# Final-norm output stage: the last normalisation and scaling divided anew between ScalarE and VectorE, with new semaphores for the output stores

A Trainium2 kernel in raw Bass, reviewed for correctness before it was run.

## The reference

~~~python
import math
import jax, jax.numpy as jnp
from jax import lax
import numpy as np
D_MODEL = 1024
BATCH = 1
SEQ = 256
DEPTH = 1
N_MIXERS = 3
N_HEADS = 16
HEAD_DIM = D_MODEL // N_HEADS
D_FF = 4 * D_MODEL
NORM_EPS = 1e-6
REL_BUCKETS = 32
REL_MAX_DIST = 128
MOBA_BLOCK = 256
MOBA_TOPK = 3
MOBA_Q_CHUNK = 16
A_IN_COLS = 3 * N_HEADS * HEAD_DIM
SWA_WINDOW = 128
SWA_BLOCK = 128
SWA_KV_HEADS = 2
SWA_GROUP = N_HEADS // SWA_KV_HEADS
B_IN_COLS = (N_HEADS + 2 * SWA_KV_HEADS) * HEAD_DIM
DSA_KV_RANK = D_MODEL // 4
DSA_IDX_HEADS = 8
DSA_IDX_DIM = 64
DSA_TOPK_MAX = 256
DSA_Q_CHUNK = 128
C_SPLITS = [N_HEADS * HEAD_DIM, DSA_KV_RANK, DSA_IDX_HEADS * DSA_IDX_DIM, DSA_IDX_DIM, DSA_IDX_HEADS]
C_IN_COLS = sum(C_SPLITS)
N_A = len(range(0, DEPTH, N_MIXERS))
N_B = len(range(1, DEPTH, N_MIXERS))
N_C = len(range(2, DEPTH, N_MIXERS))
kernel_name = "hybrid_moba_swa_dsa_trunk"
def rmsnorm(x, g):
    xf = x.astype(jnp.float32)
    y = xf * lax.rsqrt(jnp.mean(xf * xf, axis=-1, keepdims=True) + NORM_EPS)
    return (y * g.astype(jnp.float32)).astype(x.dtype)
def rel_bucket(dist):
    n = jnp.maximum(dist, 0)
    max_exact = REL_BUCKETS // 2
    nf = jnp.maximum(n, 1).astype(jnp.float32)
    large = max_exact + (jnp.log(nf / max_exact) / math.log(REL_MAX_DIST / max_exact)
                         * (REL_BUCKETS - max_exact)).astype(jnp.int32)
    large = jnp.minimum(large, REL_BUCKETS - 1)
    return jnp.where(n < max_exact, n, large)
def squared_relu_mlp(h, w_up, w_down):
    return jnp.square(jax.nn.relu(h @ w_up)) @ w_down
def moba_attention(h, w_in, w_out, rel_bias):
    B, S, _ = h.shape
    H, dh, BLK, QC = N_HEADS, HEAD_DIM, MOBA_BLOCK, MOBA_Q_CHUNK
    q, k, v = jnp.split(h @ w_in, 3, axis=-1)
    to_heads = lambda t: t.reshape(B, S, H, dh).transpose(0, 2, 1, 3)
    q, k, v = to_heads(q), to_heads(k), to_heads(v)
    nb = -(-S // BLK)
    pad = ((0, 0), (0, 0), (0, nb * BLK - S), (0, 0))
    k, v = jnp.pad(k, pad), jnp.pad(v, pad)
    kb = k.reshape(B, H, nb, BLK, dh)
    vb = v.reshape(B, H, nb, BLK, dh)
    k_mean = jnp.mean(kb, axis=3)
    n_sel = min(MOBA_TOPK, nb)
    scale = dh ** -0.5
    bias_hb = rel_bias.T
    b_idx = jnp.arange(B)[:, None, None, None]
    h_idx = jnp.arange(H)[None, :, None, None]
    blk_ids = jnp.arange(nb)
    j_in = jnp.arange(BLK)
    def chunk(start):
        qc = lax.dynamic_slice_in_dim(q, start, QC, axis=2)
        t = start + jnp.arange(QC)
        qb = start // BLK
        gate = jnp.einsum('bhqd,bhnd->bhqn', qc, k_mean).astype(jnp.float32)
        gate = jnp.where(blk_ids < qb, gate, -jnp.inf)
        _, sel = lax.top_k(gate, n_sel)
        valid = sel < qb
        k_sel = kb[b_idx, h_idx, sel]
        v_sel = vb[b_idx, h_idx, sel]
        s_past = jnp.einsum('bhqd,bhqnkd->bhqnk', qc, k_sel).astype(jnp.float32) * scale
        dist_past = t[:, None, None] - (sel[..., None] * BLK + j_in)
        s_past = s_past + bias_hb[h_idx[..., None], rel_bucket(dist_past)]
        s_past = jnp.where(valid[..., None], s_past, -jnp.inf).reshape(B, H, QC, n_sel * BLK)
        k_own = lax.dynamic_slice_in_dim(k, qb * BLK, BLK, axis=2)
        v_own = lax.dynamic_slice_in_dim(v, qb * BLK, BLK, axis=2)
        s_own = jnp.einsum('bhqd,bhkd->bhqk', qc, k_own).astype(jnp.float32) * scale
        dist_own = t[:, None] - (qb * BLK + j_in)[None, :]
        s_own = s_own + rel_bias[rel_bucket(dist_own)].transpose(2, 0, 1)
        s_own = jnp.where(dist_own >= 0, s_own, -jnp.inf)
        p = jax.nn.softmax(jnp.concatenate([s_past, s_own], axis=-1), axis=-1)
        p_past = p[..., :n_sel * BLK].reshape(B, H, QC, n_sel, BLK).astype(v.dtype)
        p_own = p[..., n_sel * BLK:].astype(v.dtype)
        return (jnp.einsum('bhqnk,bhqnkd->bhqd', p_past, v_sel)
                + jnp.einsum('bhqk,bhkd->bhqd', p_own, v_own))
    o = lax.map(chunk, jnp.arange(S // QC) * QC)
    o = o.transpose(1, 0, 3, 2, 4).reshape(B, S, H * dh)
    return o @ w_out
def swa_sink_attention(h, w_in, sinks, w_out, rel_bias):
    B, S, _ = h.shape
    HKV, G, dh, BLK = SWA_KV_HEADS, SWA_GROUP, HEAD_DIM, SWA_BLOCK
    proj = h @ w_in
    nq = N_HEADS * dh
    q = proj[..., :nq].reshape(B, S, HKV, G, dh)
    k = proj[..., nq:nq + HKV * dh].reshape(B, S, HKV, dh)
    v = proj[..., nq + HKV * dh:].reshape(B, S, HKV, dh)
    nb = S // BLK
    qb = q.reshape(B, nb, BLK, HKV, G, dh)
    pad = ((0, 0), (BLK, 0), (0, 0), (0, 0))
    kp = jnp.pad(k, pad).reshape(B, nb + 1, BLK, HKV, dh)
    vp = jnp.pad(v, pad).reshape(B, nb + 1, BLK, HKV, dh)
    k_band = jnp.concatenate([kp[:, :-1], kp[:, 1:]], axis=2)
    v_band = jnp.concatenate([vp[:, :-1], vp[:, 1:]], axis=2)
    s = jnp.einsum('bnqkgd,bnskd->bnkgqs', qb, k_band).astype(jnp.float32) * dh ** -0.5
    dist = BLK + jnp.arange(BLK)[:, None] - jnp.arange(2 * BLK)[None, :]
    key_pos = jnp.arange(nb)[:, None] * BLK - BLK + jnp.arange(2 * BLK)[None, :]
    mask = ((dist >= 0) & (dist < SWA_WINDOW))[None] & (key_pos >= 0)[:, None, :]
    bias = rel_bias[rel_bucket(dist)].transpose(2, 0, 1).reshape(HKV, G, BLK, 2 * BLK)
    s = jnp.where(mask[None, :, None, None], s + bias, -jnp.inf)
    sink = jnp.broadcast_to(sinks.astype(jnp.float32).reshape(HKV, G)[None, None, :, :, None, None],
                            s.shape[:-1] + (1,))
    p = jax.nn.softmax(jnp.concatenate([s, sink], axis=-1), axis=-1)[..., :-1]
    o = jnp.einsum('bnkgqs,bnskd->bnqkgd', p.astype(v.dtype), v_band)
    return o.reshape(B, S, N_HEADS * dh) @ w_out
def dsa_attention(h, w_in, kv_norm, w_uk, w_uv, w_out, rel_bias):
    B, S, _ = h.shape
    H, dh, HI, dI, QC = N_HEADS, HEAD_DIM, DSA_IDX_HEADS, DSA_IDX_DIM, DSA_Q_CHUNK
    q, c_kv, q_idx, k_idx, w_idx = jnp.split(h @ w_in, list(np.cumsum(C_SPLITS)[:-1]), axis=-1)
    q = q.reshape(B, S, H, dh)
    c = rmsnorm(c_kv, kv_norm)
    q_lat = jnp.einsum('bthd,rhd->bthr', q, w_uk) * dh ** -0.5
    q_idx = q_idx.reshape(B, S, HI, dI)
    w_idx = w_idx * HI ** -0.5
    top_k = min(DSA_TOPK_MAX, S // 4)
    key_pos = jnp.arange(S)
    b_idx = jnp.arange(B)[:, None, None]
    def chunk(start):
        t = start + jnp.arange(QC)
        qi = lax.dynamic_slice_in_dim(q_idx, start, QC, axis=1)
        wi = lax.dynamic_slice_in_dim(w_idx, start, QC, axis=1)
        rel = jax.nn.relu(jnp.einsum('bqhd,bsd->bqhs', qi, k_idx).astype(jnp.float32) * dI ** -0.5)
        score = jnp.einsum('bqh,bqhs->bqs', wi.astype(jnp.float32), rel)
        score = jnp.where(key_pos[None, None, :] <= t[None, :, None], score, -jnp.inf)
        _, sel = lax.top_k(score, top_k)
        valid = sel <= t[None, :, None]
        c_sel = c[b_idx, sel]
        ql = lax.dynamic_slice_in_dim(q_lat, start, QC, axis=1)
        s = jnp.einsum('bqhr,bqkr->bhqk', ql, c_sel).astype(jnp.float32)
        s = s + rel_bias[rel_bucket(t[None, :, None] - sel)].transpose(0, 3, 1, 2)
        s = jnp.where(valid[:, None], s, -jnp.inf)
        p = jax.nn.softmax(s, axis=-1).astype(c.dtype)
        o_lat = jnp.einsum('bhqk,bqkr->bqhr', p, c_sel)
        return jnp.einsum('bqhr,rhd->bqhd', o_lat, w_uv)
    o = lax.map(chunk, jnp.arange(S // QC) * QC)
    o = o.transpose(1, 0, 2, 3, 4).reshape(B, S, H * dh)
    return o @ w_out
def setup_inputs(seed: int = 0) -> dict:
    key = jax.random.key(seed)
    ks = jax.random.split(key, 20)
    nrm = lambda k, shape, fan_in: jax.random.normal(k, shape, jnp.float32) * fan_in ** -0.5
    gain = lambda k, shape: 1.0 + 0.02 * jax.random.normal(k, shape, jnp.float32)
    D, HD = D_MODEL, N_HEADS * HEAD_DIM
    return {
        "x": jax.random.normal(ks[0], (BATCH, SEQ, D), jnp.float32),
        "rel_bias": 0.5 * jax.random.normal(ks[1], (REL_BUCKETS, N_HEADS), jnp.float32),
        "norm_mix": gain(ks[2], (DEPTH, D)),
        "norm_mlp": gain(ks[3], (DEPTH, D)),
        "mlp_up": nrm(ks[4], (DEPTH, D, D_FF), D),
        "mlp_down": nrm(ks[5], (DEPTH, D_FF, D), D_FF),
        "a_w_in": nrm(ks[6], (N_A, D, A_IN_COLS), D),
        "a_w_out": nrm(ks[7], (N_A, HD, D), HD),
        "b_w_in": nrm(ks[8], (N_B, D, B_IN_COLS), D),
        "b_sinks": 0.5 * jax.random.normal(ks[9], (N_B, N_HEADS), jnp.float32),
        "b_w_out": nrm(ks[10], (N_B, HD, D), HD),
        "c_w_in": nrm(ks[11], (N_C, D, C_IN_COLS), D),
        "c_kv_norm": gain(ks[12], (N_C, DSA_KV_RANK)),
        "c_w_uk": nrm(ks[13], (N_C, DSA_KV_RANK, N_HEADS, HEAD_DIM), DSA_KV_RANK),
        "c_w_uv": nrm(ks[14], (N_C, DSA_KV_RANK, N_HEADS, HEAD_DIM), DSA_KV_RANK),
        "c_w_out": nrm(ks[15], (N_C, HD, D), HD),
        "final_norm": gain(ks[16], (D,)),
    }
def reference(x, rel_bias, norm_mix, norm_mlp, mlp_up, mlp_down, a_w_in, a_w_out,
              b_w_in, b_sinks, b_w_out, c_w_in, c_kv_norm, c_w_uk, c_w_uv, c_w_out, final_norm):
    h = x
    for i in range(DEPTH):
        kind, j = i % N_MIXERS, i // N_MIXERS
        y = rmsnorm(h, norm_mix[i])
        if kind == 0:
            y = moba_attention(y, a_w_in[j], a_w_out[j], rel_bias)
        elif kind == 1:
            y = swa_sink_attention(y, b_w_in[j], b_sinks[j], b_w_out[j], rel_bias)
        else:
            y = dsa_attention(y, c_w_in[j], c_kv_norm[j], c_w_uk[j], c_w_uv[j], c_w_out[j], rel_bias)
        h = h + y
        h = h + squared_relu_mlp(rmsnorm(h, norm_mlp[i]), mlp_up[i], mlp_down[i])
    return rmsnorm(h, final_norm)
_drawn_inputs = setup_inputs
def setup_inputs(seed=0):
    import zlib
    import numpy as np
    out = dict(_drawn_inputs(seed))
    spreads = {}
    factors = {'norm_mix': 7.759, 'norm_mlp': 10.056, 'final_norm': 8.176}
    for name, (base, spread) in spreads.items():
        noise = np.random.default_rng([zlib.crc32(name.encode()), seed]).standard_normal(out[name].shape)
        drawn = base * np.exp(spread * noise) if base else spread * noise
        out[name] = __import__('jax').numpy.asarray(drawn.astype(out[name].dtype))
    for name, factor in factors.items():
        out[name] = (out[name] * factor).astype(out[name].dtype)
    return out
~~~

## The kernel before

This version failed with a data race:

~~~text
PsumBankConflict: PSUM bank conflict (core 0): Activation READ(bank0) and the earlier DVE READ(bank0) both use PSUM bank 0, partitions 0-31, and nothing orders them: the earlier instruction is DVE instruction #380 and engine Activation is only synchronized with DVE instructions through #379. Two engines may not access one 2048-byte PSUM bank within the same 32-partition quadrant at the same time, reads included and whether or not their bytes overlap (here partitions 0-127 on DVE and 0-127 on Activation): the bank is one single-ported RAM per partition and the hardware does not arbitrate. On trn2 the NEFF runs to completion and NRT reports TRAINIUM_NC_ERROR_TYPE_PSUM_COLLISION (NRT_EXEC_COMPLETED_WITH_ERR, code 1004), a colliding read can return corrupted data and a colliding Activation or DVE write is mostly dropped; measured for every pairing of a PE write, an Activation read or write and a DVE read or write in one block, clean across quadrants and across banks. Order the two with a semaphore wait, or put them on different banks. (neuron-cc's scheduler fences such pairs, in a pass concourse does not run; Tile serializes the accesses to each PSUM bank.)
[cut]
~~~

Parts that the change does not touch are left out, as marked.

~~~python
from contextlib import ExitStack
import numpy as np
import concourse.bass as bass
from concourse import mybir
F32 = mybir.dt.float32
F32R = mybir.dt.float32r
ALU = mybir.AluOpType
ACT = mybir.ActivationFunctionType
P = 128
D = 1024
T = 256
TB = T // P
KB = D // P
HEADS = 16
DH = D // HEADS
PAIRS = HEADS // 2
F = 4 * D
CW = 256
CHUNKS_IN = D // CW
CHUNKS_OUT = D // CW
CHUNKS_UP = F // CW
CE = D * CW // P
HALF = CE // 2
SLOTS = 4
OUT0 = 3 * CHUNKS_IN
MLP0 = OUT0 + CHUNKS_OUT
WHOLE_MIX = 3
WHOLE = 1
SPLIT0 = 2 * (MLP0 - WHOLE)
PIECES = 4
FILL = 3
YT_FIRST = 5
ROOT = 1.0 / 32
assert ROOT * ROOT * D == 1.0
IN_PARTS = [(0, "v"), (0, "q"), (0, "k")] + [(c, part) for c in range(1, CHUNKS_IN) for part in "qkv"]
PART_BASE = {"q": 0, "k": D, "v": 2 * D}
BUCKETS = 32
MAX_DIST = 128
BV = P + T
EPS = 1e-6
MASKED = 3.0e38
SCALE = DH ** -0.5
HI, LO = 0, 1
def shape_constants():
# ... lines 45 to 47 left out
    bucket = np.where(n < exact, n, np.minimum(large, BUCKETS - 1))
    return {"bucket_onehot": (np.arange(BUCKETS)[:, None] == bucket[None, :]).astype(np.float32)}
def build(nc, x, rel_bias, norm_mix, norm_mlp, mlp_up, mlp_down, w_in, w_out, final_norm,
          bucket_onehot, out):
# ... lines 52 to 57 left out
    bias_dram = nc.dram_tensor("bias_by_distance", [HEADS, BV], F32, kind="Internal").ap()
    with ExitStack() as ctx:
        def sb(name, shape, dt=F32):
            return ctx.enter_context(nc.sbuf_tensor(name, shape, dt))
        def sem(name):
            return ctx.enter_context(nc.semaphore(name))
        h_sb = sb("h_sb", [P, TB, D])
        y_sb = sb("y_sb", [P, TB, D])
        yT = sb("yT", [P, KB, 2, T], F32R)
        raw = sb("raw", [P, SLOTS, CE])
# ... lines 68 to 81 left out
        hT = sb("hT", [P, 2, 2, 2, T], F32R)
        gain = sb("gain", [P, D])
        squares = sb("squares", [P, 2, 512])
        mix_rows = sb("mix_rows", [KB, P])
# ... lines 86 to 92 left out
        rinv = sb("rinv", [P, 4, TB])
        stat = sb("stat", [P, 6, 6])
        SS0, SS1, SS2, PART_VAR, SD, RSTD = range(6)
        MEAN, INV, INV_ROOT = SS2, RSTD, SD
        bank = [ctx.enter_context(nc.psum_tensor(f"bank{i}", [P, 512], F32)) for i in range(8)]
        UNIT = [0, 1]
        FIRST_UNIT = {"q": [0, 1], "k": [4, 5]}
        SCORE = [2, 3, 4, 5]
        VALUES = [6, 7]
        MIX = 2
        BIAS = 3
        IDLE = 7
        ACC = [[0, 1], [2, 3]]
        UP = [4, 5]
        NORM = [[4, 5], [6, 7]]
        SPREAD = [4, 5]
        FIRST = [[4, 4, 6, 6, 5, 5, 5, 5], [6, 6, 6, 6, 7, 7, 7, 7]]
        raw_full = [sem(f"raw_full{i}") for i in range(SLOTS)]
        x_half = [sem(f"x_half{i}") for i in range(2)]
        x_next = sem("x_next")
        ident_made, tables_loaded = sem("ident_made"), sem("tables_loaded")
        mix_loaded, mix_turned, mix_ready = sem("mix_loaded"), sem("mix_turned"), sem("mix_ready")
        gain_next, bias_loaded = sem("gain_next"), sem("bias_loaded")
        bias_summed, bias_vec, bias_stored = sem("bias_summed"), sem("bias_vec"), sem("bias_stored")
        v_piece = [sem(f"v_piece{i}") for i in range(PIECES - 1)]
        q_first, fill_made, yf_done = sem("q_first"), sem("fill_made"), sem("yf_done")
        warm_made, sd_done = sem("warm_made"), sem("sd_done")
        square0_act, eps_made = sem("square0_act"), sem("eps_made")
        spread_done, yn_done, ylo0_pool = sem("spread_done"), sem("yn_done"), sem("ylo0_pool")
        hi_done, lo_done = sem("hi_done"), sem("lo_done")
        ss_early, ss_late, var_done = sem("ss_early"), sem("ss_late"), sem("var_done")
        gained, inv_scaled = sem("gained"), sem("inv_scaled")
        rstd_done, y_done = sem("rstd_done"), sem("y_done")
        yt_done, yhi_done, ylo_done = sem("yt_done"), sem("yhi_done"), sem("ylo_done")
        unit_done, v_ready, part_done, qk_ready = sem("unit_done"), sem("v_ready"), sem("part_done"), sem("qk_ready")
        scores_done, biased, exp_done = sem("scores_done"), sem("biased"), sem("exp_done")
        rinv_done, normed = sem("rinv_done"), sem("normed")
        pt_done, pt_ready = sem("pt_done"), sem("pt_ready")
        pv_done, othi_done, ot_ready = sem("pv_done"), sem("othi_done"), sem("ot_ready")
        mix_done, wout_used, h_done = sem("mix_done"), sem("wout_used"), sem("h_done")
        up_done, upart_done, z_done = sem("up_done"), sem("upart_done"), sem("z_done")
        s_done, hhi_done, hT_ready = sem("s_done"), sem("hhi_done"), sem("hT_ready")
        down_done, mlp_done, seeded = sem("down_done"), sem("mlp_done"), sem("seeded")
        mean_part, mean_done, inv_done = sem("mean_part"), sem("mean_done"), sem("inv_done")
        out_ready, stored = sem("out_ready"), sem("stored")
        block = ctx.enter_context(nc.Block())
        def cols(slot_tensor, slot):
            return slot_tensor[:, slot, :].rearrange("p (k n) -> p k n", k=KB)
        def rows(slot_tensor, slot):
            return slot_tensor[:, slot, :].rearrange("p (k n) -> p k n", k=2)
        def yN(ks, tb):
            return y_sb[:, tb, :].rearrange("p (k n) -> p k n", k=KB)[:, ks, :]
        def unit_of(c, part):
            return 2 * IN_PARTS.index((c, part))
        def unit_bank(c, part, i):
            return bank[FIRST_UNIT[part][i] if c == 0 else UNIT[i]]
        @block.sync
        def _(sp):
            def load(slot, src, split):
                if split is not None:
                    sp.wait_ge(lo_done, split)
                n = CE // src.shape[1]
                nc.sync.dma_start(raw[:, slot, :].rearrange("p (k n) -> p k n", n=n), src
                                  ).then_inc(raw_full[slot], 16)
            for b in range(2):
                own = slice(b * 512, (b + 1) * 512)
                nc.sync.dma_start(h_sb[:, 0, own], x_rows[0][:, own]).then_inc(x_half[b], 16)
            for i in range(PIECES):
                if i == 2:
                    nc.sync.dma_start(h_sb[:, 1, :], x_rows[1]).then_inc(x_next, 16)
                ks = slice(i * KB // PIECES, (i + 1) * KB // PIECES)
                nc.sync.dma_start(cols(raw, 0)[:, ks, :], w_in_v[:, ks, 2 * D:2 * D + CW]
                                  ).then_inc(v_piece[i] if i < PIECES - 1 else raw_full[0], 16)
            nc.sync.dma_start(cols(raw, 1)[:, 0:4, :], w_in_v[:, 0:4, 0:CW]).then_inc(q_first, 16)
            nc.sync.dma_start(cols(raw, 1)[:, 4:8, :], w_in_v[:, 4:8, 0:CW]).then_inc(raw_full[1], 16)
            for t, (c, part) in enumerate(IN_PARTS):
                if t > WHOLE:
                    own = slice(PART_BASE[part] + c * CW, PART_BASE[part] + (c + 1) * CW)
                    if t == SLOTS:
                        sp.wait_ge(unit_done, TB)
                    load(t % SLOTS, w_in_v[:, :, own], 2 * (t - SLOTS - WHOLE) + 2 if t > SLOTS else None)
            for q in range(CHUNKS_OUT):
                load(q, w_out_v[:, 2 * q:2 * q + 2, :], 2 * (OUT0 + q - SLOTS - WHOLE) + 2)
            with sp.Fori(0, CHUNKS_UP // 2) as i:
                for r in range(2):
                    load(2 * r, up_v[:, :, bass.ds(i * 2 * CW + r * CW, CW)], 8 * i + SPLIT0 - 6 + 4 * r)
                    load(2 * r + 1, down_v[:, bass.ds(i * 4 + 2 * r, 2), :], 8 * i + SPLIT0 - 4 + 4 * r)
            for tb in range(TB):
                for b in range(2):
                    own = slice(b * 512, (b + 1) * 512)
                    sp.wait_ge(out_ready, 2 * tb + b + 1)
                    nc.sync.dma_start(out_rows[tb][:, own], y_sb[:, tb, own]).then_inc(stored, 16)
            sp.wait_ge(stored, 16 * 2 * TB)
            sp.wait_ge(bias_stored, 16)
        @block.gpsimd
        def _(pool):
            pool.wait_ge(warm_made, 1)
            nc.gpsimd.affine_select(ident[:], warm[:, 0:P], [[-1, P]], ALU.is_equal, 0.0, base=0,
                                    channel_multiplier=1).then_inc(ident_made, 1)
            nc.gpsimd.memset(bv_sb[:, T:BV], MASKED).then_inc(fill_made, 1)
            pool.wait_ge(fill_made, 1)
            pool.wait_ge(bias_vec, 1)
            nc.gpsimd.dma_start(bias_dram, bv_sb[:]).then_inc(bias_stored, 16)
            for b in range(2):
                pool.wait_ge(yhi_done, b + 1)
                ks, tok = slice(4 * b, 4 * b + 4), slice(0, P)
                nc.gpsimd.tensor_tensor(yT[:, ks, LO, tok], yN(ks, 0), yT[:, ks, HI, tok].bitcast(F32),
                                        ALU.subtract).then_inc(ylo0_pool, 1)
            pool.wait_ge(bias_stored, 16)
            pool.wait_ge(raw_full[2], 16)
            def tiles(a):
                src = bass.AP(tensor=bias_dram.tensor, offset=bias_dram.offset + a * (4 * BV),
                              ap=[[1, P], [BV, 4], [1, T]])
                nc.gpsimd.dma_start(bias_sb[:], src).then_inc(bias_loaded, 16)
            tiles(0)
            for a in range(1, CHUNKS_IN):
                pool.wait_ge(biased, 4 * a)
                tiles(a)
                if a == 2:
                    nc.gpsimd.dma_start(gain[:], norm_mlp.partition_broadcast(P).rearrange("p a d -> p (a d)")
                                        ).then_inc(gain_next, 16)
            pool.wait_ge(y_done, 2 * TB)
            nc.gpsimd.dma_start(gain[:], final_norm.partition_broadcast(P)).then_inc(gain_next, 16)
        @block.tensor
        def _(pe):
            mm = nc.tensor.matmul
            def transposes_first(tb):
                for k in range(KB):
                    if tb == 0 and k == 4:
                        pe.wait_ge(mix_loaded, 16)
                        nc.tensor.transpose(bank[MIX][:, 0:KB], mix_rows[:], ident[0:KB, 0:KB]).then_inc(mix_turned, 1)
                    if tb == 0 and k % 4 == 0:
                        pe.wait_ge(x_half[k // 4], 16)
                    if tb == 1 and k == 0:
                        pe.wait_ge(x_next, 16)
                    last = nc.tensor.transpose(bank[FIRST[tb][k]][:, k % 4 * P:(k % 4 + 1) * P],
# ... lines 229 to 231 left out
            def spread_factor(tb):
                pe.wait_ge(rstd_done, tb + 1)
                per_row = stat[:, tb, RSTD:RSTD + 1]
                same = bass.AP(tensor=per_row.tensor, offset=per_row.offset, ap=[per_row.ap[0], [0, P]])
                mm(bank[SPREAD[tb]][:, 0:P], same, ident[:], start=True, stop=True).then_inc(spread_done, 1)
            def transposes(tb, b):
                pe.wait_ge(y_done, 2 * tb + b + 1)
                for k in range(4):
                    last = nc.tensor.transpose(bank[NORM[tb][b]][:, k * P:(k + 1) * P],
                                               y_sb[:, tb, (4 * b + k) * P:(4 * b + k + 1) * P], ident[:])
                last.then_inc(yt_done, 1)
            def unit_free(n):
# ... lines 244 to 250 left out
            def v_first(tb):
                acc = bank[UNIT[tb]][:, 0:CW]
                wf = cols(raw, 0)
                for k in range(KB):
                    if k == 3 and tb == 0:
                        spread_factor(0)
                    if k == 4 and tb == 0:
                        transposes_first(1)
                    if k == 0 and tb == 1:
                        spread_factor(1)
                    if k in ((0, 2, 4) if tb == 0 else (0, 4)):
                        pe.wait_ge(yf_done, k // 2 + 1 if tb == 0 else k // 4 + 4)
                    if tb == 0 and k % (KB // PIECES) == 0:
                        i = k // (KB // PIECES)
                        pe.wait_ge(v_piece[i] if i < PIECES - 1 else raw_full[0], 16)
                    last = mm(acc, yF[:, k, tb * P:(tb + 1) * P], wf[:, k, :], start=(k == 0), stop=(k == KB - 1))
                last.then_inc(unit_done, 1)
            def v_unit(c, tb):
# ... lines 269 to 273 left out
                acc = bank[UNIT[tb]][:, 0:CW]
                tok = slice(tb * P, (tb + 1) * P)
                for k in range(KB):
                    mm(acc, yT[:, k, HI, tok], wh[:, k, :], start=(k == 0), stop=False)
# ... lines 278 to 286 left out
            def first_tile(part):
                n = unit_of(0, part)
                wh, wl = cols(w_hi, n // 2), cols(w_lo, n // 2)
                for i in range(2):
                    if part == "q":
                        unit_free(n + i)
                    for k in range(KB):
                        if i == 0 and k % 4 == 0:
                            pe.wait_ge(hi_done, n - 2 * WHOLE + k // 4 + 1)
                        if i == 0 and k % 4 == 0 and part == "q":
                            pe.wait_ge(ylo0_pool, k // 4 + 1)
                            pe.wait_ge(ylo_done, k // 4 + 1)
                        mm(unit_bank(0, part, i)[:], wh[:, k, i * P:(i + 1) * P], yT[:, k, :, :], start=(k == 0),
                           stop=False, skip_group_check=True)
                for i in range(2):
                    for k in range(KB):
                        if i == 0 and k % 4 == 0:
                            pe.wait_ge(lo_done, n - 2 * WHOLE + k // 4 + 1)
                        last = mm(unit_bank(0, part, i)[:, 0:T], wl[:, k, i * P:(i + 1) * P], yT[:, k, HI, :],
# ... lines 306 to 318 left out
            def scores(a):
                for p in range(2):
                    pe.wait_ge(qk_ready, 4 * a + 3 + p)
                    heads = [(bank[SCORE[2 * p + h]], slice(h * DH, (h + 1) * DH)) for h in range(2)]
                    for dst, dims in heads:
                        mm(dst[:, 0:P], qT[dims, p, P:T], kT[dims, p, 0:P], start=True, stop=True)
# ... lines 325 to 334 left out
            def values(a):
# ... lines 336 to 338 left out
                for p in range(2):
                    pe.wait_ge(pt_ready, 4 * a + 2 * p + 2)
                    heads = [(bank[VALUES[p]][h * DH:(h + 1) * DH, :], 2 * p + h,
                              slice((2 * p + h) * DH, (2 * p + h + 1) * DH)) for h in range(2)]
                    for dst, s, own in heads:
                        mm(dst[:, 0:T], v_sb[:, a % 2, 0, own], pT[:, s, P:3 * P], start=True, stop=False)
# ... lines 345 to 347 left out
            def accumulate(lhs, slot, r, tb, start, stop, halves=(0, 1)):
                wh, wl = rows(w_hi, slot), rows(w_lo, slot)
                for l, w, first in ((HI, wh, start), (HI, wl, False), (LO, wh, False)):
                    for c in halves:
                        last = mm(bank[ACC[tb][c]][:], lhs(l), w[:, r, c * 512:(c + 1) * 512],
                                  start=first, stop=(stop and l == LO), skip_group_check=True)
                return last
            def mix(tb, k):
# ... lines 356 to 358 left out
                last = accumulate(lambda l: oT[:, k, l, tb * P:(tb + 1) * P], q, k % 2, tb, k == 0, False)
                if tb == 1 and k % 2:
                    last.then_inc(wout_used, 1)
            def mix_last():
# ... lines 363 to 368 left out
            def mix_columns(c):
                for k in range(WHOLE_MIX, PAIRS):
                    last = accumulate(lambda l: oT[:, k, l, P:T], k // 2, k % 2, 1, False, k == PAIRS - 1, (c,))
                    if c == 1 and k in (3, 5):
                        last.then_inc(wout_used, 1)
                    if c == 1 and k == PAIRS - 3:
                        transposes(1, 0)
                last.then_inc(mix_done, 1)
            def up(f, par, last=False):
                pe.wait_ge(hi_done, 4 * f + SPLIT0 + 2)
                for i in range(2):
                    pe.wait_ge(z_done, 2 * f + i - 1)
                    wide(bank[UP[i]], 2 * par, i)
                    if i == 0 and last:
                        pe.wait_ge(lo_done, 4 * f + SPLIT0 + 2)
                    if last:
# ... lines 385 to 415 left out
            def down_last(tb):
                pe.wait_ge(lo_done, 4 * CHUNKS_UP + SPLIT0)
                pe.wait_ge(hT_ready, 2 * CHUNKS_UP)
                for c in range(2):
                    for i in range(2):
                        last = accumulate(lambda l: hT[:, 1, i, l, tb * P:(tb + 1) * P], 3, i, tb, False,
                                          i == 1, (c,))
                    last.then_inc(mlp_done, 1)
            def step(f, par, first=False):
                up(f + 1, 1 - par)
# ... lines 426 to 496 left out
        def _(act):
            def hi(slot, half, full, used=None):
                act.wait_ge(raw_full[slot], full)
                if used is not None:
                    act.wait_ge(used[0], used[1])
                part_of = slice(half * HALF, (half + 1) * HALF)
                nc.scalar.copy(w_hi[:, slot, part_of], raw[:, slot, part_of]).then_inc(hi_done, 1)
            def hi_tile(t, half):
                hi(t % SLOTS, half, 16 * (t // SLOTS + 1), (unit_done, 2 * (t - SLOTS) + 2) if t > SLOTS else None)
            def hi_mlp(f, par, down, half, used):
                hi(2 * par + down, half, 8 * (f - par) + 16 * (MLP0 // SLOTS + 1), used)
            def norm_square(n, tb, b, ready, signal):
                act.wait_ge(*ready)
                own = slice(b * 512, (b + 1) * 512)
                nc.scalar.activation(squares[:, b, :], h_sb[:, tb, own], ACT.Square, scale=ROOT,
                                     accum_out=stat[:, TB * n + tb, SS0 + b:SS0 + b + 1]).then_inc(signal, 1)
            def seed(tb):
                act.wait_ge(mean_done, tb + 1)
                for c in range(2):
                    own = slice(c * 512, (c + 1) * 512)
                    nc.scalar.activation(bank[ACC[tb][c]][:], h_sb[:, tb, own], ACT.Copy,
                                         scale=stat[:, TB + tb, MEAN:MEAN + 1]).then_inc(seeded, 1)
            def out_square(tb, c, signal):
                act.wait_ge(inv_scaled, tb + 1)
                act.wait_ge(mlp_done, 2 * tb + c + 1)
                nc.scalar.activation(squares[:, c, :], bank[ACC[tb][c]][:], ACT.Square,
                                     scale=stat[:, TB + tb, INV_ROOT:INV_ROOT + 1],
                                     accum_out=stat[:, 2 * TB + tb, SS0 + c:SS0 + c + 1]).then_inc(signal, 1)
            def norm_root(i, last, squared, varied):
                act.wait_ge(*squared)
                act.wait_ge(var_done, varied)
                nc.scalar.activation(stat[:, i, SD:SD + 1], stat[:, i, last:last + 1], ACT.Sqrt,
                                     bias=stat[:, i, PART_VAR:PART_VAR + 1]).then_inc(sd_done, 1)
            def yT_hi_first(tb, b):
                act.wait_ge(yn_done, 2 * tb + b + 1)
                ks, tok = slice(4 * b, 4 * b + 4), slice(tb * P, (tb + 1) * P)
                nc.scalar.copy(yT[:, ks, HI, tok], yN(ks, tb)).then_inc(yhi_done, 1)
            def yT_hi(tb, b):
                act.wait_ge(yt_done, YT_FIRST + 2 * tb + b + 1)
                nc.scalar.copy(yT[:, 4 * b:4 * b + 4, HI, tb * P:(tb + 1) * P],
                               bank[NORM[tb][b]][:].rearrange("p (k n) -> p k n", k=4)).then_inc(yhi_done, 1)
            def v_scaled(tb):
                act.wait_ge(unit_done, tb + 1)
                act.wait_ge(rstd_done, tb + 1)
                nc.scalar.activation(v_sb[:, 0, tb, :], bank[UNIT[tb]][:, 0:CW], ACT.Copy,
                                     scale=stat[:, tb, RSTD:RSTD + 1]).then_inc(v_ready, 1)
            def v_copy(c, tb):
                act.wait_ge(unit_done, unit_of(c, "v") + tb + 1)
                nc.scalar.copy(v_sb[:, c % 2, tb, :], bank[UNIT[tb]][:, 0:CW]).then_inc(v_ready, 1)
            def qk_part(c, part_, i):
                act.wait_ge(unit_done, unit_of(c, part_) + i + 1)
                if (c, part_) in ((0, "k"), (1, "q")):
                    act.wait_ge(qk_ready, 2 * c + i + 1)
                nc.scalar.activation(part[:, i, :], unit_bank(c, part_, i)[:, T:2 * T], ACT.Copy,
                                     scale=-SCALE if part_ == "q" else 1.0).then_inc(part_done, 1)
            def softmax_exp(a, s):
                act.wait_ge(biased, 4 * a + s + 1)
                for tb, own in ((0, slice(0, P)), (1, slice(P, 3 * P))):
                    last = nc.scalar.activation(probs[:, s, own], probs[:, s, own], ACT.Exp,
                                                bias=negmax[:, s, tb:tb + 1], scale=-1.0,
                                                accum_out=rowsum[:, s, tb:tb + 1])
                last.then_inc(exp_done, 1)
# ... lines 559 to 580 left out
            act.wait_ge(x_half[0], 16)
            nc.scalar.activation(squares[:, 0, :], h_sb[:, 0, 0:512], ACT.Square, scale=ROOT,
                                 accum_out=stat[:, 0, SS0:SS0 + 1]).then_inc(square0_act, 1)
            act.wait_ge(x_half[1], 16)
            nc.scalar.activation(squares[:, 1, :], h_sb[:, 0, 512:D], ACT.Square, scale=ROOT,
                                 accum_out=stat[:, 0, SS1:SS1 + 1]).then_inc(square0_act, 1)
            norm_root(0, SS1, (square0_act, 2), 1)
            act.wait_ge(bias_summed, 1)
            nc.scalar.activation(bv_sb[:, 0:T], bank[BIAS][0:HEADS, 0:T], ACT.Copy, scale=-1.0).then_inc(bias_vec, 1)
            act.wait_ge(x_next, 16)
            act.wait_ge(square0_act, 2)
            nc.scalar.activation(squares[:].rearrange("p b n -> p (b n)"), h_sb[:, 1, :], ACT.Square, scale=ROOT,
                                 accum_out=stat[:, 1, SS0:SS0 + 1]).then_inc(square0_act, 1)
            act.wait_ge(eps_made, 1)
            norm_root(1, SS0, (square0_act, 3), 1)
# ... lines 596 to 657 left out
            for half in range(2):
                hi_mlp(0, 0, 0, half, (wout_used, 1))
            norm_square(1, 0, 0, (h_done, 1), ss_early)
            norm_square(1, 0, 1, (h_done, 2), ss_late)
            seed(0)
# ... lines 663 to 667 left out
            hi_mlp(1, 1, 0, 0, (wout_used, 3))
            act.wait_ge(ss_early, 1)
            norm_square(1, 1, 0, (h_done, 3), ss_early)
            yT_hi(1, 1)
            hi_mlp(1, 1, 0, 1, (wout_used, 3))
            hi_mlp(1, 1, 1, 0, (mix_done, 4))
            for i in range(2):
                up_part(0, i)
            for i in range(2):
                h_hi(0, 0, i)
            hi_mlp(1, 1, 1, 1, (mix_done, 4))
            act.wait_ge(ss_late, 1)
            norm_square(1, 1, 1, (h_done, 4), ss_late)
            seed(1)
            step(0, 0, first=True)
            step(1, 1)
            with act.Fori(2, CHUNKS_UP - 2, 2) as f:
                step(f, 0)
                step(f + 1, 1)
            step(CHUNKS_UP - 2, 0, last=True)
            for tb in range(TB):
                act.wait_ge(ss_early, TB + tb)
                out_square(tb, 0, ss_early)
                act.wait_ge(ss_late, TB + tb)
                out_square(tb, 1, ss_late)
                norm_root(2 * TB + tb, SS1, (ss_late, TB + tb + 1), tb + 2)
        @block.vector
        def _(dve):
            v = nc.vector
            def f32(ap):
                return ap.bitcast(F32)
            def lo(slot, half, count):
                dve.wait_ge(hi_done, count + 1)
                own = slice(half * HALF, (half + 1) * HALF)
                v.tensor_tensor(w_lo[:, slot, own], raw[:, slot, own], f32(w_hi[:, slot, own]), ALU.subtract
                                ).then_inc(lo_done, 1)
            def lo_tile(t, half):
                lo(t % SLOTS, half, 2 * (t - WHOLE) + half)
            def lo_mlp(f, par, down, half):
                lo(2 * par + down, half, 4 * f + SPLIT0 + 2 * down + half)
            def part_mean(tb):
                i = 2 * TB + tb
                dve.wait_ge(ss_early, TB + tb + 1)
                v.tensor_scalar(stat[:, i, PART_VAR:PART_VAR + 1], stat[:, i, SS0:SS0 + 1], EPS, None, ALU.add
                                ).then_inc(var_done, 1)
            def gain_rows(tb, b):
                if tb == 0 and b == 0:
                    dve.wait_ge(gain_next, 16)
                dve.wait_ge(h_done, 2 * tb + b + 1)
                own = slice(b * 512, (b + 1) * 512)
                v.tensor_tensor(y_sb[:, tb, own], h_sb[:, tb, own], gain[:, own], ALU.mult).then_inc(y_done, 1)
            def mean_inverse(tb):
                i = TB + tb
                dve.wait_ge(ss_early, tb + 1)
                v.tensor_scalar(stat[:, i, PART_VAR:PART_VAR + 1], stat[:, i, SS0:SS0 + 1], EPS, None, ALU.add
                                ).then_inc(mean_part, 1)
                dve.wait_ge(ss_late, tb + 1)
                dve.wait_ge(mean_part, tb + 1)
                v.tensor_tensor(stat[:, i, MEAN:MEAN + 1], stat[:, i, SS1:SS1 + 1],
                                stat[:, i, PART_VAR:PART_VAR + 1], ALU.add).then_inc(mean_done, 1)
                dve.wait_ge(mean_done, tb + 1)
                v.reciprocal(stat[:, i, INV:INV + 1], stat[:, i, MEAN:MEAN + 1]).then_inc(inv_done, 1)
                dve.wait_ge(inv_done, tb + 1)
                v.tensor_scalar(stat[:, i, INV_ROOT:INV_ROOT + 1], stat[:, i, INV:INV + 1], ROOT, None, ALU.mult
                                ).then_inc(inv_scaled, 1)
            def out_gain(tb, b):
                if tb == 0 and b == 0:
                    dve.wait_ge(gain_next, 32)
                dve.wait_ge(inv_done, tb + 1)
                dve.wait_ge(mlp_done, 2 * tb + b + 1)
                own = slice(b * 512, (b + 1) * 512)
                v.scalar_tensor_tensor(y_sb[:, tb, own], bank[ACC[tb][b]][:], stat[:, TB + tb, INV:INV + 1],
                                       gain[:, own], ALU.mult, ALU.mult).then_inc(gained, 1)
            def scale_rows(tb, b):
                i = 2 * TB + tb
                if b == 0:
                    dve.wait_ge(sd_done, TB + tb + 1)
                    v.reciprocal(stat[:, i, RSTD:RSTD + 1], stat[:, i, SD:SD + 1]).then_inc(rstd_done, 1)
                    dve.wait_ge(gained, 2 * tb + 2)
                    dve.wait_ge(rstd_done, TB + tb + 1)
                own = slice(b * 512, (b + 1) * 512)
                v.tensor_scalar(y_sb[:, tb, own], y_sb[:, tb, own], stat[:, i, RSTD:RSTD + 1], None, ALU.mult
                                ).then_inc(out_ready, 1)
            def root_inverse(tb):
                dve.wait_ge(sd_done, tb + 1)
                v.reciprocal(stat[:, tb, RSTD:RSTD + 1], stat[:, tb, SD:SD + 1]).then_inc(rstd_done, 1)
            def yT_scaled(tb, b):
                if b == 0:
                    dve.wait_ge(spread_done, tb + 1)
                dve.wait_ge(yf_done, 2 * tb + b + 2)
                ks, tok = slice(4 * b, 4 * b + 4), slice(tb * P, (tb + 1) * P)
                per_row = bank[SPREAD[tb]][:, 0:P]
                spread = bass.AP(tensor=per_row.tensor, offset=per_row.offset,
                                 ap=[per_row.ap[0], [0, 4], per_row.ap[1]])
                v.tensor_tensor(yN(ks, tb), yF[:, ks, tok], spread, ALU.mult).then_inc(yn_done, 1)
            def yT_whole(tb, k0, n, ready):
                dve.wait_ge(yt_done, ready)
                turned = bank[FIRST[tb][k0]][:, k0 % 4 * P:(k0 % 4 + n) * P].rearrange("p (k n) -> p k n", k=n)
                per_dim = mixT[:, k0:k0 + n]
                spread = bass.AP(tensor=per_dim.tensor, offset=per_dim.offset, ap=[*per_dim.ap, [0, P]])
                v.tensor_tensor(yF[:, k0:k0 + n, tb * P:(tb + 1) * P], turned, spread, ALU.mult).then_inc(yf_done, 1)
            def yT_lo_first(b):
                dve.wait_ge(yhi_done, 2 + b + 1)
                ks, tok = slice(4 * b, 4 * b + 4), slice(P, T)
                v.tensor_tensor(yT[:, ks, LO, tok], yN(ks, 1), f32(yT[:, ks, HI, tok]), ALU.subtract
                                ).then_inc(ylo_done, 1)
# ... lines 774 to 779 left out
            def qk_sum(c, part_, i):
                dve.wait_ge(part_done, 4 * c + 2 * (part_ == "k") + i + 1)
                dst = qT[:, i, ::-1] if part_ == "q" else kT[:, i, :]
                v.scalar_tensor_tensor(dst, unit_bank(c, part_, i)[:, 0:T], -SCALE if part_ == "q" else 1.0, part[:, i, :],
                                       ALU.mult, ALU.add).then_inc(qk_ready, 1)
            def add_bias(a, s):
                if s == 0:
                    dve.wait_ge(bias_loaded, a * 16 + 16)
                dve.wait_ge(scores_done, 4 * a + s + 1)
                for tb, own, bias in ((0, slice(0, P), slice(P, T)), (1, slice(P, 3 * P), slice(0, T))):
                    last = v.tensor_tensor_reduce(probs[:, s, own], bank[SCORE[s]][:, own], bias_sb[:, s, bias],
                                                  1.0, MASKED, ALU.add, ALU.min,
# ... lines 792 to 796 left out
            def sum_inverse(a, s):
                dve.wait_ge(exp_done, 4 * a + s + 1)
                v.reciprocal(rinv[:, s, :], rowsum[:, s, :]).then_inc(rinv_done, 1)
            def normalise(a, s):
                dve.wait_ge(rinv_done, 4 * a + s + 1)
                for tb, own in ((0, slice(0, P)), (1, slice(P, 3 * P))):
                    last = v.tensor_scalar(probs[:, s, own], probs[:, s, own], rinv[:, s, tb:tb + 1], None, ALU.mult)
                last.then_inc(normed, 1)
            def softmax(a, unit=None):
                add_bias(a, 0)
                add_bias(a, 1)
                if unit is not None:
                    qk_sum(unit, "q", 0)
                sum_inverse(a, 0)
# ... lines 811 to 824 left out
            def residual(tb, c):
                dve.wait_ge(mix_done, 2 * tb + c + 1)
                own = slice(c * 512, (c + 1) * 512)
                v.tensor_tensor(h_sb[:, tb, own], bank[ACC[tb][c]][:], h_sb[:, tb, own], ALU.add).then_inc(h_done, 1)
            def up_sum(f, i):
                dve.wait_ge(upart_done, 2 * f + i + 1)
                v.tensor_tensor(z_sb[:, i, :], bank[UP[i]][:, 0:T], part[:, i, :], ALU.add).then_inc(z_done, 1)
                dve.wait_ge(z_done, 2 * f + i + 1)
                v.scalar_tensor_tensor(s_sb[:, i, :], z_sb[:, i, :], 0.0, z_sb[:, i, :], ALU.max, ALU.mult
                                       ).then_inc(s_done, 1)
            def h_lo(f, par, i):
# ... lines 836 to 846 left out
            v.memset(warm[:], 1.0).then_inc(warm_made, 1)
            v.memset(stat[:, 1, PART_VAR:PART_VAR + 1], EPS).then_inc(eps_made, 1)
            dve.wait_ge(ident_made, 1)
            dve.wait_ge(mix_turned, 1)
            v.tensor_copy(mixT[:], bank[MIX][:, 0:KB]).then_inc(mix_ready, 1)
            dve.wait_ge(square0_act, 1)
            v.tensor_scalar(stat[:, 0, PART_VAR:PART_VAR + 1], stat[:, 0, SS0:SS0 + 1], EPS, None, ALU.add
                            ).then_inc(var_done, 1)
            dve.wait_ge(mix_ready, 1)
# ... lines 856 to 935 left out
            residual(1, 1)
            gain_rows(1, 1)
            lo_mlp(0, 0, 1, 1)
            yT_lo(1, 1)
            lo_mlp(1, 1, 0, 0)
            for i in range(2):
                up_sum(0, i)
            lo_mlp(1, 1, 0, 1)
            for i in range(2):
                h_lo(0, 0, i)
            lo_mlp(1, 1, 1, 0)
            mean_inverse(1)
            lo_mlp(1, 1, 1, 1)
            for i in range(2):
                up_sum(1, i)
                lo_mlp(2, 0, 0, i)
                h_lo(1, 1, i)
            step(1, 1)
            with dve.Fori(2, CHUNKS_UP - 2, 2) as f:
                step(f, 0)
                step(f + 1, 1)
            step(CHUNKS_UP - 2, 0, last=True)
            for tb in range(TB):
                out_gain(tb, 0)
                part_mean(tb)
                out_gain(tb, 1)
                scale_rows(tb, 0)
                scale_rows(tb, 1)
_INS = ["x", "rel_bias", "norm_mix", "norm_mlp", "mlp_up", "mlp_down", "a_w_in", "a_w_out", "final_norm"]
def kernel(**inputs):
    import concourse.bacc as _bacc
    from concourse.bass_utils import run_bass_kernel_spmd as _run
    nc = _bacc.Bacc("TRN2", target_bir_lowering=False, num_devices=1)
    arrays, args = {}, []
    for name, a in [(n, np.ascontiguousarray(inputs[n])) for n in _INS] + list(shape_constants().items()):
        arrays[f"in_{name}_dram"] = a
        args.append(nc.dram_tensor(f"in_{name}_dram", a.shape, mybir.dt.from_np(a.dtype), kind="ExternalInput").ap())
    out = nc.dram_tensor("out_0_dram", (1, T, D), F32, kind="ExternalOutput").ap()
    build(nc, *args, out)
    r = _run(nc, [arrays], core_ids=[0])
    return r.results[0]["out_0_dram"]
~~~

## The change

The last stage squares the accumulated rows on ScalarE, forms the root-mean-square factor and writes normalised, gained rows. The change makes VectorE read each accumulator bank only after ScalarE has squared it. The left half is gained on VectorE and scaled in place on ScalarE. The right half gets a gain row premultiplied by `INV` ahead of time, so one fused instruction finishes it once the reciprocal root is known. Separate ready semaphores let each half be stored as soon as it is done.

~~~diff
--- before.py
+++ after.py
@@ -120,9 +120,9 @@
         square0_act, eps_made = sem("square0_act"), sem("eps_made")
         spread_done, yn_done, ylo0_pool = sem("spread_done"), sem("yn_done"), sem("ylo0_pool")
         hi_done, lo_done = sem("hi_done"), sem("lo_done")
         ss_early, ss_late, var_done = sem("ss_early"), sem("ss_late"), sem("var_done")
-        gained, inv_scaled = sem("gained"), sem("inv_scaled")
+        gained, inv_scaled, left_made = sem("gained"), sem("inv_scaled"), sem("left_made")
         rstd_done, y_done = sem("rstd_done"), sem("y_done")
         yt_done, yhi_done, ylo_done = sem("yt_done"), sem("yhi_done"), sem("ylo_done")
         unit_done, v_ready, part_done, qk_ready = sem("unit_done"), sem("v_ready"), sem("part_done"), sem("qk_ready")
         scores_done, biased, exp_done = sem("scores_done"), sem("biased"), sem("exp_done")
@@ -133,9 +133,9 @@
         up_done, upart_done, z_done = sem("up_done"), sem("upart_done"), sem("z_done")
         s_done, hhi_done, hT_ready = sem("s_done"), sem("hhi_done"), sem("hT_ready")
         down_done, mlp_done, seeded = sem("down_done"), sem("mlp_done"), sem("seeded")
         mean_part, mean_done, inv_done = sem("mean_part"), sem("mean_done"), sem("inv_done")
-        out_ready, stored = sem("out_ready"), sem("stored")
+        left_ready, right_ready, stored = sem("left_ready"), sem("right_ready"), sem("stored")
         block = ctx.enter_context(nc.Block())
         def cols(slot_tensor, slot):
             return slot_tensor[:, slot, :].rearrange("p (k n) -> p k n", k=KB)
         def rows(slot_tensor, slot):
@@ -177,11 +177,10 @@
                 for r in range(2):
                     load(2 * r, up_v[:, :, bass.ds(i * 2 * CW + r * CW, CW)], 8 * i + SPLIT0 - 6 + 4 * r)
                     load(2 * r + 1, down_v[:, bass.ds(i * 4 + 2 * r, 2), :], 8 * i + SPLIT0 - 4 + 4 * r)
             for tb in range(TB):
-                for b in range(2):
-                    own = slice(b * 512, (b + 1) * 512)
-                    sp.wait_ge(out_ready, 2 * tb + b + 1)
+                for own, ready in ((slice(0, 512), left_ready), (slice(512, D), right_ready)):
+                    sp.wait_ge(ready, tb + 1)
                     nc.sync.dma_start(out_rows[tb][:, own], y_sb[:, tb, own]).then_inc(stored, 16)
             sp.wait_ge(stored, 16 * 2 * TB)
             sp.wait_ge(bias_stored, 16)
         @block.gpsimd
@@ -521,8 +520,13 @@
                 act.wait_ge(mlp_done, 2 * tb + c + 1)
                 nc.scalar.activation(squares[:, c, :], bank[ACC[tb][c]][:], ACT.Square,
                                      scale=stat[:, TB + tb, INV_ROOT:INV_ROOT + 1],
                                      accum_out=stat[:, 2 * TB + tb, SS0 + c:SS0 + c + 1]).then_inc(signal, 1)
+            def out_scale(tb):
+                act.wait_ge(left_made, tb + 1)
+                act.wait_ge(rstd_done, TB + tb + 1)
+                nc.scalar.activation(y_sb[:, tb, 0:512], y_sb[:, tb, 0:512], ACT.Copy,
+                                     scale=stat[:, 2 * TB + tb, RSTD:RSTD + 1]).then_inc(left_ready, 1)
             def norm_root(i, last, squared, varied):
                 act.wait_ge(*squared)
                 act.wait_ge(var_done, varied)
                 nc.scalar.activation(stat[:, i, SD:SD + 1], stat[:, i, last:last + 1], ACT.Sqrt,
@@ -690,8 +694,9 @@
                 out_square(tb, 0, ss_early)
                 act.wait_ge(ss_late, TB + tb)
                 out_square(tb, 1, ss_late)
                 norm_root(2 * TB + tb, SS1, (ss_late, TB + tb + 1), tb + 2)
+                out_scale(tb)
         @block.vector
         def _(dve):
             v = nc.vector
             def f32(ap):
@@ -729,26 +734,26 @@
                 v.reciprocal(stat[:, i, INV:INV + 1], stat[:, i, MEAN:MEAN + 1]).then_inc(inv_done, 1)
                 dve.wait_ge(inv_done, tb + 1)
                 v.tensor_scalar(stat[:, i, INV_ROOT:INV_ROOT + 1], stat[:, i, INV:INV + 1], ROOT, None, ALU.mult
                                 ).then_inc(inv_scaled, 1)
-            def out_gain(tb, b):
-                if tb == 0 and b == 0:
+            def gain_right(tb):
+                if tb == 0:
                     dve.wait_ge(gain_next, 32)
                 dve.wait_ge(inv_done, tb + 1)
-                dve.wait_ge(mlp_done, 2 * tb + b + 1)
-                own = slice(b * 512, (b + 1) * 512)
-                v.scalar_tensor_tensor(y_sb[:, tb, own], bank[ACC[tb][b]][:], stat[:, TB + tb, INV:INV + 1],
-                                       gain[:, own], ALU.mult, ALU.mult).then_inc(gained, 1)
-            def scale_rows(tb, b):
+                v.tensor_scalar(y_sb[:, tb, 512:D], gain[:, 512:D], stat[:, TB + tb, INV:INV + 1], None, ALU.mult
+                                ).then_inc(gained, 1)
+            def out_left(tb):
+                dve.wait_ge(ss_early, TB + tb + 1)
+                v.scalar_tensor_tensor(y_sb[:, tb, 0:512], bank[ACC[tb][0]][:], stat[:, TB + tb, INV:INV + 1],
+                                       gain[:, 0:512], ALU.mult, ALU.mult).then_inc(left_made, 1)
+            def out_right(tb):
                 i = 2 * TB + tb
-                if b == 0:
-                    dve.wait_ge(sd_done, TB + tb + 1)
-                    v.reciprocal(stat[:, i, RSTD:RSTD + 1], stat[:, i, SD:SD + 1]).then_inc(rstd_done, 1)
-                    dve.wait_ge(gained, 2 * tb + 2)
-                    dve.wait_ge(rstd_done, TB + tb + 1)
-                own = slice(b * 512, (b + 1) * 512)
-                v.tensor_scalar(y_sb[:, tb, own], y_sb[:, tb, own], stat[:, i, RSTD:RSTD + 1], None, ALU.mult
-                                ).then_inc(out_ready, 1)
+                dve.wait_ge(sd_done, TB + tb + 1)
+                v.reciprocal(stat[:, i, RSTD:RSTD + 1], stat[:, i, SD:SD + 1]).then_inc(rstd_done, 1)
+                dve.wait_ge(gained, tb + 1)
+                dve.wait_ge(rstd_done, TB + tb + 1)
+                v.scalar_tensor_tensor(y_sb[:, tb, 512:D], bank[ACC[tb][1]][:], stat[:, i, RSTD:RSTD + 1],
+                                       y_sb[:, tb, 512:D], ALU.mult, ALU.mult).then_inc(right_ready, 1)
             def root_inverse(tb):
                 dve.wait_ge(sd_done, tb + 1)
                 v.reciprocal(stat[:, tb, RSTD:RSTD + 1], stat[:, tb, SD:SD + 1]).then_inc(rstd_done, 1)
             def yT_scaled(tb, b):
@@ -955,13 +960,13 @@
                 step(f, 0)
                 step(f + 1, 1)
             step(CHUNKS_UP - 2, 0, last=True)
             for tb in range(TB):
-                out_gain(tb, 0)
+                gain_right(tb)
+            for tb in range(TB):
+                out_left(tb)
                 part_mean(tb)
-                out_gain(tb, 1)
-                scale_rows(tb, 0)
-                scale_rows(tb, 1)
+                out_right(tb)
 _INS = ["x", "rel_bias", "norm_mix", "norm_mlp", "mlp_up", "mlp_down", "a_w_in", "a_w_out", "final_norm"]
 def kernel(**inputs):
     import concourse.bacc as _bacc
     from concourse.bass_utils import run_bass_kernel_spmd as _run
~~~

## The check

The check is the build for the chip, then a run in the instruction-level simulator with its race detector on. The run must end, and the outputs must be finite and agree with the reference within bounds. The ways it can end:

A. it passes
B. a data race: two accesses to the same memory (SBUF, PSUM or DRAM) that nothing orders, a PSUM bank conflict among them
C. a semaphore race: a wait that different increments can meet, or an increment or clear that is not ordered with a wait and can change what the wait sees
D. deadlock or hang: instructions wait on each other for ever, whether the build finds the cycle, the simulator stops, or the run times out
E. NaN or inf turns up in an output or on the way
F. wrong values: finite, but they differ from the reference by more than the check allows
G. a read of memory that was never written or still holds another tile's data, or an access out of bounds
H. the build refuses the kernel: no space, an operand or instruction that the hardware rules do not allow, or a check of the builder such as low-precision accumulation
I. the chip stops the program with an error

## The review, before the run

**PSUM banks, the riskiest place.** `ACC` is `[[0, 1], [2, 3]]`. PE writes these banks in `down_last`, ScalarE reads them in `out_square`, and VectorE reads them in `out_left` and `out_right`. The PSUM page of the Trainium skill counts two reads of one bank and quadrant as a collision, so the two readers need an order.
- Left bank: `out_left` waits `ss_early` at `TB + tb + 1`, which is 3 then 4. The two `norm_square(1, tb, 0)` calls give 1 and 2, and `out_square(tb, 0)` gives 3 and 4. The ScalarE read is therefore over.
- Right bank: `out_right` waits `sd_done` at 3 and 4. `norm_root` posts that after waiting `ss_late` at 3 and 4, which `out_square(tb, 1)` posts.
- VectorE no longer waits on `mlp_done`. `out_square` still does, so the PE writes are ordered through ScalarE.
- Overlaps fall on different banks. `out_left(0)` on bank 0 may run beside `out_square(0, 1)` on bank 1, and `out_right(0)` on bank 1 beside `out_square(1, 0)` on bank 2.
- The old report, synchronised through #379 with #380 in conflict, fits the old `out_gain(0, 0)` directly after the last `h_lo`. The run had reached the tail.

**Early write of `y_sb`.** `gain_right` writes `y_sb[:, tb, 512:D]` without waiting for the MLP. The last earlier readers are the PE `transposes`. Before this point VectorE has passed `up_sum`, which waits `upart_done`. ScalarE posts that from `up` results, and those need the transposed rows. PE matmuls complete in program order, so the transposes are finished. ScalarE and Pool reads of `yN` precede `gain_rows`, which already overwrote the buffer.

**`gain`.** The `final_norm` load waits `y_done` at 4, after all four `gain_rows`. `gain_right(0)` waits `gain_next` at 32, and later uses follow it on the same engine.

**Same-engine hazards on VectorE.**
- `gain_right` to `out_right`: `gained` reaches 1 and 2, and the waits are `tb + 1`.
- The reciprocal to its use as a scalar: `rstd_done` is 2 from the first norm, then 3 and 4, and the wait is `TB + tb + 1`.
- `INV`: `gain_right` waits `inv_done` at 1 and 2 before any `out_left`.

**Left half on ScalarE.** `out_scale` waits `left_made` at `tb + 1` and `rstd_done` at `TB + tb + 1`, so both the rows and the factor are complete. The in-place activation uses the same access pattern for input and output. `left_ready` follows it.

**Stores.** SP waits `left_ready` and `right_ready` at 1 and 2. Four DMAs of 16 match `16 * 2 * TB = 64`. Each new semaphore has one incrementing engine. About 75 semaphores are declared, against the 256 on the core, of which some are reserved.

**Deadlock.**
- ScalarE runs `out_square(0,0)`, `out_square(0,1)`, `norm_root`, `out_scale(0)`, and then block 1.
- `norm_root` needs `var_done` at 2. That comes from `part_mean(0)`, which needs only `ss_early` at 3.
- `out_scale(0)` needs `left_made` at 1 and `rstd_done` at 3. Both come from VectorE work that needs only `ss_early` at 3 and `sd_done` at 3, already posted.
- `out_left(1)` needs `ss_early` at 4, which follows `out_scale(0)`. There is no cycle.

**Legality.** `out_right` has one PSUM tensor, one SBUF tensor and a `[P, 1]` scalar, all starting at partition 0. It updates its second input in place, as `residual` already does.

**Numerics.** The left half is `acc * INV * gain * RSTD`. The right half is `acc * RSTD * (gain * INV)`. The products match the old tail up to rounding. `out_square` scales by `INV / 32`, so its sum is the mean square of `acc * INV`.

**Least trusted.** The early `gain_right` write deserves the least trust, since its ordering rests on a long chain through partly omitted code. Next is the final accuracy, because the earlier run stopped before comparing outputs.

Chances: A 89, B 4, C 1, D 1, E 0.5, F 3, G 0.5, H 1, I 0.
Forecast: A

## The result

The version passed the check. It also gave the right result on a Trainium2 chip.

## Why

The outcome turns on the accumulator banks 0 to 3. In the version before, `out_gain` on VectorE and `out_square` on ScalarE both became free to read `bank[ACC[tb][b]]` once `mlp_done` arrived, and neither waited for the other. The run before stopped on such a pair: an Activation read of bank 0 against an earlier DVE read of bank 0. The numbers in the report fit `out_gain(0, 0)` as #380, placed just after the last `h_lo` as #379, since ScalarE learns of VectorE's progress through PE's wait on `hT_ready`. The report does not name the source line, so this mapping is inferred.

**Left bank.** `out_left` now waits `dve.wait_ge(ss_early, TB + tb + 1)`, which is 3 and then 4. The two `norm_square(1, tb, 0)` calls supply 1 and 2. `out_square(tb, 0, ss_early)` supplies 3 and 4 when its bank read is complete. A wait of `TB + tb` would be one too low: for block 0 it is met before `out_square(0, 0)` has run, and the collision would be back (not run).

**Right bank.** `out_right` waits `dve.wait_ge(sd_done, TB + tb + 1)`. `norm_root` posts that count after waiting `ss_late` at `TB + tb + 1`, which `out_square(tb, 1, ss_late)` posts. VectorE no longer waits on `mlp_done` itself. PE's last writes are ordered through `act.wait_ge(mlp_done, 2 * tb + c + 1)` in `out_square`.

**Early gain row.** `gain_right(tb)` may write `y_sb[:, tb, 512:D]` before the down projection is done, so the earlier readers of those bytes must have finished. The transposes of block 1, half 1, bring `yt_done` to 9. On ScalarE, `yT_hi(1, 1)` waits for `YT_FIRST + 2 * tb + b + 1` = 9 and stands before `up_part(0, i)`. VectorE's `up_sum` waits `upart_done` and stands well before `gain_right`. The body of `up_part` is left out, so its increment of `upart_done` is read from the name and the count.

**Gain vector.** The `final_norm` load waits `y_done` at `2 * TB`, so the four `gain_rows` have finished with the old contents. `gain_right(0)` then waits `gain_next` at 32.

**Counts.** `gained` used to rise twice per block and now rises once, and its wait became `tb + 1`. Had the old `2 * tb + 2` stayed, block 1 would have waited for 4 where only 2 arrive, and the run would have hung (not run). The two halves are now finished by different engines. `left_ready` and `right_ready` each have one incrementing engine, so SP's wait cannot be met by the other half. One shared `out_ready` would have allowed that (not run).

**Deadlock.** On ScalarE, `norm_root` stands before `out_scale(tb)`. It posts the `sd_done` that VectorE needs before the reciprocal can raise `rstd_done`, for which `out_scale` waits. With the two lines swapped, ScalarE would wait on a result of its own later instruction (not run). On VectorE, `part_mean(tb)` stands before `out_right(tb)`, so `var_done` reaches `tb + 2` in time.

**Numerics.** The left half is `acc * INV * gain`, then times `RSTD`. The right half is `acc * RSTD` times the stored `gain * INV`. The products are the same up to rounding.

The evidence does not settle how large the error margin was, or whether the new division of work is faster.

## On a chip

The simulator's detector judges ordering, but its pass does not show which accesses really overlap in time on silicon or what rounding ScalarE's tables give; here the version also gave the right result on a Trainium2 chip. That a missed pair of bank reads would matter there rests on the Trainium skill's "PSUM — Partial Sum Buffer" page, which says that such reads raise an error and can return wrong data.

## The review in hindsight

The forecast was right. The deciding step was counting `ss_early` to 3 and 4 and following `sd_done` back through `norm_root` to `out_square(tb, 1)`, which shows that both VectorE reads come after the ScalarE reads of the same banks. The review also noticed that the dropped `mlp_done` wait is still carried by `out_square`, and that reads which may overlap fall on different banks.

Two arguments could have been tighter. The early `gain_right` write was called a "long chain through partly omitted code". The printed ScalarE program already places `yT_hi(1, 1)`, with its wait for `yt_done` at 9, before `up_part(0, i)`, which shortens the chain. The deadlock trace says that `out_scale(0)` rests on VectorE work that "needs only `ss_early` at 3 and `sd_done` at 3". That work also stands behind both `gain_right` calls, which need `gain_next` at 32 and `inv_done` at 2. The review had covered those waits under `gain` and `INV`, so the conclusion stands.

## What to carry to other kernels

When two engines read one PSUM bank, give the second reader a wait on the first reader's completion; a shared wait on the producer orders neither against the other, and reads alone are enough for a conflict. When a tail is divided anew between engines, recount every semaphore whose increments per trip changed, and give each engine's finished half its own semaphore. When a write is moved earlier than the wait that used to guard it, find the last reader of those bytes and the wait that still covers it.
